# A change to a kernel

A Trainium2 kernel in raw Bass. Each change is traced through the code before it is run; then its result is given, and at the end why.

## The inputs

From the reference program:

~~~python
D_MODEL = 1024
BATCH = 1
SEQ = 256
DEPTH = 2
DEC_BATCH = 8
DEC_SEQ = 16
PAST_LEN = 512
CHUNK = 64
N_A_LAYERS = DEPTH // 2
N_B_LAYERS = DEPTH - N_A_LAYERS
RWKV_HEAD = 64
RWKV_HEADS = D_MODEL // RWKV_HEAD
DECAY_LORA = 64
AAA_LORA = 64
GATE_LORA = 128
GN_EPS = 64e-5
DIFF_HEADS = 8
DIFF_DH = D_MODEL // (2 * DIFF_HEADS)
ROT_DIM = DIFF_DH // 4
ROPE_THETA = 500000.0
Q_BLOCK = 128
SUBLN_EPS = 1e-5
PEER_HEADS = 8
PEER_KEYS = 128
PEER_EXPERTS = PEER_KEYS * PEER_KEYS
PEER_DKEY = 256
PEER_DHALF = PEER_DKEY // 2
PEER_TOPK = 16
PEER_ROWS = 64
DN_ALPHA = (2.0 * DEPTH) ** 0.25
DN_BETA = (8.0 * DEPTH) ** -0.25
LN_EPS = 1e-5
kernel_name = "yoco_rwkv7_diffattn_peer_stream_step"
F32 = jnp.float32
~~~

The reference program's inputs, by name, type and shape:

~~~text
x_prompt: float32 [1, 256, 1024]
x_sample: float32 [8, 16, 1024]
state_wkv: float32 [1, 8, 16, 64, 64]
state_shift: float32 [1, 8, 1, 1024]
cache_k: float32 [8, 512, 8, 2, 64]
cache_v: float32 [8, 512, 8, 128]
rwkv_mu: float32 [1, 6, 1024]
rwkv_w_rkv: float32 [1, 3, 1024, 1024]
rwkv_w0: float32 [1, 1024]
rwkv_w1: float32 [1, 1024, 64]
rwkv_w2: float32 [1, 64, 1024]
rwkv_a0: float32 [1, 1024]
rwkv_a1: float32 [1, 1024, 64]
rwkv_a2: float32 [1, 64, 1024]
rwkv_g1: float32 [1, 1024, 128]
rwkv_g2: float32 [1, 128, 1024]
rwkv_k_k: float32 [1, 1024]
rwkv_k_a: float32 [1, 1024]
rwkv_r_k: float32 [1, 16, 64]
rwkv_lnx_g: float32 [1, 1024]
rwkv_lnx_b: float32 [1, 1024]
rwkv_w_out: float32 [1, 1024, 1024]
w_kv: float32 [1024, 2048]
diff_w_q: float32 [1, 1024, 1024]
diff_lambda: float32 [1, 4, 64]
diff_subln_g: float32 [1, 128]
diff_w_o: float32 [1, 1024, 1024]
ln_mix_g: float32 [2, 1024]
ln_mix_b: float32 [2, 1024]
ln_ffn_g: float32 [2, 1024]
ln_ffn_b: float32 [2, 1024]
peer_w_query: float32 [2, 1024, 2048]
peer_sub_keys: float32 [2, 2, 128, 128]
peer_u: float32 [2, 16384, 1024]
peer_v: float32 [2, 16384, 1024]
~~~

## The kernel

This version passes the check below. Parts that the changes do not touch are left out, as marked.

~~~python
import math
from contextlib import ExitStack, contextmanager
import numpy as np
import concourse.bass as bass
from concourse import mybir
F32 = mybir.dt.float32
U32 = mybir.dt.uint32
I32 = mybir.dt.int32
ALU = mybir.AluOpType
ACT = mybir.ActivationFunctionType
AX = mybir.AxisListType
P = 128
D = 1024
KD = D // P
HALF = 512
SEQ = 256
DEC_BATCH, DEC_SEQ, PAST = 8, 16, 512
TILES = 3
TOK = TILES * P
L = 16
NCH = P // L
H, N = 16, 64
DH, DD = 8, 64
ROT = DD // 4
PH, PK, PTOP = 8, 128, 16
# ... lines 26 to 36 left out
    at, where = 0, {}
# ... lines 38 to 67 left out
class Signal:
# ... lines 69 to 72 left out
    def by(self, n=1):
        self.made += n
        return self.sem, n
    def at(self, n):
        return self.sem, self.base + n
    def last(self):
# ... lines 79 to 86 left out
    def sig(self, name):
        if name not in self.signals:
            self.signals[name] = Signal(self.ctx, self.nc, name)
        return self.signals[name]
# ... lines 91 to 98 left out
    before = [s.made for s in counted]
    if own is not None:
        base, made = own.base, own.made
        own.base, own.made = base + made + i * per, 0
# ... lines 103 to 105 left out
        own.base, own.made = base, made + per * times
# ... lines 107 to 109 left out
    def own(ins):
        ins.then_inc(*steps.by())
        eng.wait_ge(*steps.last())
# ... lines 113 to 119 left out
def rwkv_projections(core, io, buf):
    nc = core.nc
    ident = core.const("ident")
    with ExitStack() as ctx:
        def sb(name, shape, dt=F32):
            return ctx.enter_context(nc.sbuf_tensor(name, shape, dt))
# ... lines 126 to 156 left out
        with nc.Block() as block:
# ... lines 158 to 253 left out
            def _(dve):
# ... lines 255 to 266 left out
                for j, (m, i) in enumerate(PLAN):
                    if j >= 2:
                        dve.wait_ge(*mixed_used.at(j - 1))
                    for k in range(KD):
                        ins = dve.scalar_tensor_tensor(mixed[:, j % 2, k, :], dxT[:, k, :],
# ... lines 272 to 284 left out
def wkv_operands(core, io, buf, w, t):
# ... lines 286 to 288 left out
    with ExitStack() as ctx:
        def sb(name, shape, dt=F32):
            return ctx.enter_context(nc.sbuf_tensor(f"{name}_{t}", shape, dt))
# ... lines 292 to 297 left out
        loaded = "zakrvg"
# ... lines 299 to 304 left out
            def _(sp):
                for i, n in enumerate(loaded):
                    sp.dma_start(buf[n][:], core.spill["w" if n == "z" else n][t]).then_inc(*proj_in[i].by(16))
                for name in ("k_k", "k_a"):
                    sp.dma_start(vec[name][:], io["rwkv_" + name].broadcast_to([P, D])).then_inc(*vec_in.by(16))
                sp.dma_start(vec["r_k"][:], io["rwkv_r_k"].rearrange("a h n -> a (h n)").broadcast_to([P, D])).then_inc(*vec_in.by(16))
                sp.wait_ge(*proj_in[loaded.index("g")].at(16))
# ... lines 312 to 326 left out
            def _(pe):
                pe.wait_ge(*logd.at(1))
                _, incl = core.const("strict_incl")[:, 0:P], core.const("strict_incl")[:, P:]
                for out, ones in ((run, incl), (end, core.const("block"))):
                    for h in range(2):
                        mm = pe.matmul(out[:, h * HALF:(h + 1) * HALF], ones, z[:, h * HALF:(h + 1) * HALF])
                    mm.then_inc(*sums.by())
# ... lines 334 to 371 left out
def wkv_chunks(core, buf, w, t):
    nc = core.nc
    GH = 4
    ident = core.const("ident")
    token = {"A": buf["a"], "R": buf["r"], "B": w["B"], "K": buf["k"]}
    v = buf["v"]
    with ExitStack() as ctx:
        def sb(name, shape, dt=F32):
            return ctx.enter_context(nc.sbuf_tensor(f"{name}_{t}", shape, dt))
# ... lines 381 to 389 left out
        bank = [ctx.enter_context(nc.psum_tensor(f"bank{i}_{t}", [P, HALF], F32)) for i in range(8)]
# ... lines 391 to 399 left out
        with nc.Block() as block:
            @block.tensor
            def _(pe):
                for g in range(NG):
# ... lines 404 to 477 left out
                    for h in range(GH):
# ... lines 479 to 484 left out
                        pe.matmul(f[0:N, :], ident[0:N, 0:N], decay_diag[:, h].rearrange("p c n -> p (c n)"), start=False, stop=True).then_inc(*fp.by())
# ... lines 486 to 490 left out
            def _(act):
                for g in range(NG):
                    for h in range(GH):
# ... lines 494 to 496 left out
                        act.copy(feat[:, h].rearrange("k i t -> k (i t)"), bank[h][0:N, :]).then_inc(*feat_done.by())
                    for i, (dst, b) in enumerate(((m2t, 2), (m2, 3), (m4t, 5), (m4, 6), (m8t, 0))):
                        act.wait_ge(*pw.at(5 * g + i + 1))
                        act.copy(dst[:], quad(bank[b], P)).then_inc(*pw_done.by())
                    act.wait_ge(*y2.at(g + 1))
                    act.copy(w["Y2t"][:, g * GH:(g + 1) * GH, :], quad(bank[4], P)[0:N]).then_inc(*y2_done.by())
                    for h in range(GH):
                        act.wait_ge(*fp.at(GH * g + h + 1))
                        act.copy(w["Ft"][:, :, g * GH + h, :], bank[(5, 7)[h % 2]][0:N, :].rearrange("k (c n) -> k c n", n=N)).then_inc(*fp_done.by())
            @block.vector
            def _(dve):
                both = core.const("strict_incl").unsqueeze(1).broadcast_to([P, 2, 2 * P])
                for g in range(NG):
# ... lines 510 to 523 left out
                    for i, b in enumerate((4, 7, 1, 2)):
                        dve.wait_ge(*xp.at(4 * g + i + 1))
                        dve.wait_ge(*x_done.at(5 * g + i + 1))
                        dve.tensor_tensor(x[:, (i + 1) % 2], quad(bank[b], P), x[:, i % 2], ALU.add).then_inc(*x_done.by())
                    dve.wait_ge(*q1.at(g + 1))
                    dve.tensor_tensor(w["Q1t"][:, g * GH:(g + 1) * GH, :], quad(bank[3], P)[0:N], feat[:, :, 1, :], ALU.add).then_inc(*q1_done.by())
# ... lines 530 to 533 left out
            def _(pool):
                spread = core.const("chunk").unsqueeze(2).broadcast_to([P, NCH, N])
                for g in range(NG):
# ... lines 537 to 545 left out
                    for h in range(GH):
                        ins = pool.tensor_tensor(decay_diag[:, h], ident[0:N, 0:N].unsqueeze(1).broadcast_to([N, NCH, N]),
                                                 p_end[:, h, :].unsqueeze(2).broadcast_to([N, NCH, N]), ALU.mult)
                    ins.then_inc(*diag_done.by())
        core.end_stage()
def wkv_states(core, io, buf, w, t):
    nc = core.nc
    ident = core.const("ident")
# ... lines 554 to 557 left out
    with ExitStack() as ctx:
        def sb(name, shape, dt=F32):
            return ctx.enter_context(nc.sbuf_tensor(f"{name}_{t}", shape, dt))
        natural = sb("natural", [P, 2 if not sample else DEC_BATCH, H // 2, N])
        Yt = sb("Yt", [N, H, P])
        bank = [ctx.enter_context(nc.psum_tensor(f"sbank{i}_{t}", [P, HALF], F32)) for i in range(8)]
# ... lines 564 to 568 left out
        with nc.Block() as block:
            if sample:
                @block.sync
                def _(sp):
                    for b in range(DEC_BATCH):
                        sp.dma_start(natural[:, b], pairs(io["state_wkv"][0, b])).then_inc(*state_in.by(16))
                    for b in range(DEC_BATCH):
                        sp.wait_ge(*fin_done.at(b + 1))
                        sp.dma_start(pairs(io["wkv_s"][0, b]), natural[:, b]).then_inc(*fin_out.by(16))
                    sp.wait_ge(*fin_out.at(16 * DEC_BATCH))
            elif t == 1:
                @block.sync
                def _(sp):
                    sp.wait_ge(*fin_done.at(1))
                    sp.dma_start(pairs(io["wkv_p"][0, 0]), natural[:, 0]).then_inc(*fin_out.by(16))
                    sp.wait_ge(*fin_out.at(16))
            @block.tensor
            def _(pe):
# ... lines 587 to 591 left out
                if sample:
                    pe.wait_ge(*state_in.at(16 * DEC_BATCH))
# ... lines 594 to 601 left out
                    pe.wait_ge(*s_done.at(2 * DEC_BATCH))
# ... lines 603 to 632 left out
            def _(dve):
# ... lines 634 to 637 left out
                for c in range(NCH):
                    for half in range(2):
# ... lines 640 to 642 left out
                        dve.tensor_tensor(dst, bank[2 * (c % 2) + half][0:N, :].rearrange("k (h v) -> k h v", v=N), dst, ALU.add).then_inc(*step_done.by())
# ... lines 644 to 646 left out
                for q in range(4):
                    dve.wait_ge(*y_psum.at(q + 1))
                    dve.tensor_tensor(Yt[:, 4 * q:4 * q + 4, :], bank[q][0:N, :].rearrange("k (h t) -> k h t", t=P), w["Y2t"][:, 4 * q:4 * q + 4, :], ALU.add).then_inc(*y_sum.by())
            @block.scalar
            def _(act):
                if sample:
                    for n in range(2 * DEC_BATCH):
                        act.wait_ge(*s_psum.at(n + 1))
                        act.copy(St[:, n // 2, 8 * (n % 2):8 * (n % 2) + 8, :], bank[4 + n % 4][0:N, :].rearrange("k (h v) -> k h v", v=N)).then_inc(*s_done.by())
                for half in range(2):
                    act.wait_ge(*y_tok.at(half + 1))
                    act.copy(w["y"][:, half * HALF:(half + 1) * HALF], bank[4 + half][:]).then_inc(*y_tok_done.by())
                if t >= 1:
                    for b in range(DEC_BATCH if sample else 1):
                        act.wait_ge(*fin_psum.at(b + 1))
                        act.copy(natural[:, b].rearrange("p q k -> p (q k)"), bank[6 + b % 2][:]).then_inc(*fin_done.by())
# ... lines 663 to 673 left out
        def _(sp):
            for t in range(TILES):
                sp.dma_start(core.x_tok[:, t, :], row_tile(io["x_prompt"], io["x_sample"], t)).then_inc(*rows_back.by(16))
            sp.dma_start(gated[:], core.spill["g"].rearrange("t p d -> p t d")).then_inc(*rows_back.by(16))
            sp.wait_ge(*rows_back.at(16 * (TILES + 1)))
    core.end_stage()
def wkv_outputs(core, io, buf, w, t):
# ... lines 681 to 684 left out
    with ExitStack() as ctx:
        def sb(name, shape, dt=F32):
            return ctx.enter_context(nc.sbuf_tensor(f"{name}_{t}", shape, dt))
# ... lines 688 to 693 left out
            def _(sp):
                sp.dma_start(lnx_g[:], io["rwkv_lnx_g"].broadcast_to([P, D])).then_inc(*lnx_in.by(16))
                sp.dma_start(lnx_b[:], io["rwkv_lnx_b"].broadcast_to([P, D])).then_inc(*lnx_in.by(16))
                sp.wait_ge(*gated.at(1))
                sp.dma_start(core.spill["g"][t], gate).then_inc(*gated_out.by(16))
                sp.wait_ge(*gated_out.at(16))
            @block.scalar
            def _(act):
                act.wait_ge(*var_done.at(1))
                act.activation(rstd[:], var[:], ACT.Sqrt).then_inc(*rstd_done.by())
# ... lines 704 to 722 left out
def to_features(core, src, dst, name):
    nc = core.nc
    with ExitStack() as ctx:
        bank = [ctx.enter_context(nc.psum_tensor(f"tf{i}_{name}", [P, TOK], F32)) for i in range(4)]
        tf_psum, tf_act, tf_dve = core.sig("rows_psum"), core.sig("copied_act"), core.sig("copied_dve")
        with nc.Block() as block:
            @block.tensor
            def _(pe):
                for k in range(KD):
                    if k >= 4:
                        pe.wait_ge(*(tf_act, tf_dve)[k % 2].at((k - 4) // 2 + 1))
                    for t in range(TILES):
                        mm = pe.transpose(bank[k % 4][:, t * P:(t + 1) * P], src[:, t, k * P:(k + 1) * P], core.const("ident"))
                    mm.then_inc(*tf_psum.by())
            @block.scalar
            def _(act):
                for k in range(0, KD, 2):
                    act.wait_ge(*tf_psum.at(k + 1))
                    act.copy(dst[:, k, :], bank[k % 4][:]).then_inc(*tf_act.by())
            @block.vector
            def _(dve):
                for k in range(1, KD, 2):
                    dve.wait_ge(*tf_psum.at(k + 1))
                    dve.tensor_copy(dst[:, k, :], bank[k % 4][:]).then_inc(*tf_dve.by())
        core.end_stage()
def layer_norm_steps(core, dve, own, res, out, g, b, stats, mv, rstd, n):
    for half in range(2):
        ins = dve.bn_stats(stats[:, half, :], res[:, half * HALF:(half + 1) * HALF])
# ... lines 751 to 763 left out
def project_and_norm(core, io, actT, weight, layer, name):
    nc = core.nc
    with ExitStack() as ctx:
        def sb(name_, shape, dt=F32):
            return ctx.enter_context(nc.sbuf_tensor(f"{name_}_{name}", shape, dt))
# ... lines 769 to 778 left out
            def _(sp):
                for k in range(KD):
                    sp.dma_start(wt[:, k, :], weight[k * P:(k + 1) * P, :]).then_inc(*pn_w[k].by(16))
                sp.dma_start(g[:], io["ln_mix_g"][layer:layer + 1, :].broadcast_to([P, D])).then_inc(*pn_vec.by(16))
                sp.dma_start(b[:], io["ln_mix_b"][layer:layer + 1, :].broadcast_to([P, D])).then_inc(*pn_vec.by(16))
            @block.tensor
            def _(pe):
                for t in range(TILES):
                    for k in range(KD):
                        if t == 0:
                            pe.wait_ge(*pn_w[k].at(16))
                        for h in range(2):
                            mm = pe.matmul(acc[:, t, h * HALF:(h + 1) * HALF], actT[:, k, t * P:(t + 1) * P],
                                           wt[:, k, h * HALF:(h + 1) * HALF], start=(k == 0), stop=(k == KD - 1))
                    mm.then_inc(*pn_psum.by())
            @block.scalar
            def _(act):
                layer_norm_roots(core, act, mv, rstd)
            @block.vector
            def _(dve):
                own = in_order(dve, dve_steps)
                dve.wait_ge(*pn_vec.at(32))
                for t in range(TILES):
                    dve.wait_ge(*pn_psum.at(t + 1))
                    x = core.x_tok[:, t, :]
                    own(dve.scalar_tensor_tensor(res[:, t % 2], x, ALPHA, acc[:, t, :], ALU.mult, ALU.add))
                    layer_norm_steps(core, dve, own, res[:, t % 2], x, g[:], b[:], stats, mv, rstd, t + 1)
        core.end_stage()
def peer_scores(core, io, xT, scores, layer):
    nc = core.nc
    HC = 2 * PH
    with ExitStack() as ctx:
        def sb(name, shape, dt=F32):
            return ctx.enter_context(nc.sbuf_tensor(f"{name}_{layer}", shape, dt))
        RING, PAIR = 4, 2 * P
        wq = sb("wq", [P, RING, KD, PAIR])
        keys, keysT = sb("keys", [P, 2, P]), sb("keysT", [P, 2, P])
        qT = sb("qT", [P, HC, TOK])
        bank = [ctx.enter_context(nc.psum_tensor(f"pbank{i}_{layer}", [P, HALF], F32)) for i in range(8)]
        wq_in = [core.sig(f"loaded{i}") for i in range(RING)]
        keys_in, keys_psum, keys_done = core.sig("vectors_in"), core.sig("keysT_psum"), core.sig("keys_done")
        q_psum, q_done, s_psum, s_done = core.sig("rows_psum"), core.sig("rows_copied"), core.sig("s_psum"), core.sig("ps_done")
        with nc.Block() as block:
            @block.sync
            def _(sp):
                sp.dma_start(keys[:], io["peer_sub_keys"][layer].rearrange("c k d -> k c d")).then_inc(*keys_in.by(16))
                for i in range(PH):
                    if i >= RING:
                        sp.wait_ge(*q_psum.at(2 * (i - RING) + 2))
                    sp.dma_start(wq[:, i % RING], by_chunk(io["peer_w_query"][layer][:, i * PAIR:(i + 1) * PAIR])).then_inc(*wq_in[i % RING].by(16))
            @block.tensor
            def _(pe):
# ... lines 831 to 834 left out
                for m in range(HC):
                    if m % 2 == 0:
                        pe.wait_ge(*wq_in[m // 2 % RING].at(16 * (m // 2 // RING + 1)))
                    if m >= 3:
                        pe.wait_ge(*q_done.at(m - 2))
# ... lines 840 to 844 left out
                pe.wait_ge(*q_done.at(HC))
# ... lines 846 to 855 left out
            def _(act):
                act.wait_ge(*keys_psum.at(1))
                act.copy(keysT[:].rearrange("p c k -> p (c k)"), bank[7][:, 0:2 * P]).then_inc(*keys_done.by())
                for m in range(HC):
                    act.wait_ge(*q_psum.at(m + 1))
                    act.copy(qT[:, m, :], bank[m % 3][:, 0:TOK]).then_inc(*q_done.by())
                for n in range(TILES * HC // 4):
                    act.wait_ge(*s_psum.at(n + 1))
                    act.copy(scores[:, n // 4, 4 * (n % 4):4 * (n % 4) + 4, :].rearrange("p m k -> p (m k)"), bank[3 + n % 4][:]).then_inc(*s_done.by())
        core.end_stage()
def top16(dve, own, passed, values, places, source):
    dve.sem_inc(*passed.by())
    for n in range(len(source)):
        ins = dve.max(values[n][:, 0:8], source[n])
# ... lines 870 to 873 left out
    for n in range(len(source)):
        ins = dve.match_replace(source[n], values[n][:, 0:8], source[n], -3.0e38)
    own(ins)
    dve.sem_inc(*passed.by())
    for n in range(len(source)):
        ins = dve.max(values[n][:, 8:16], source[n])
    own(ins)
    dve.sem_inc(*passed.by())
    for n in range(len(source)):
        ins = dve.max_index(places[n][:, 8:16], values[n][:, 8:16], source[n])
    own(ins)
def peer_experts(core, io, scores, layer):
# ... lines 886 to 889 left out
    HC = 2 * PH
    TOPK_STEPS = 25
    u_rows, v_rows = (io[n].rearrange("l e d -> (l e) d") for n in ("peer_u", "peer_v"))
    with ExitStack() as ctx:
        def sb(name, shape, dt=F32):
            return ctx.enter_context(nc.sbuf_tensor(f"{name}_{layer}", shape, dt))
# ... lines 896 to 904 left out
        top, top_at = sb("top", [P, PH, PTOP]), sb("top_at", [P, PH, PTOP], U32)
# ... lines 906 to 927 left out
        with nc.Block() as block:
            @block.sync
            def _(sp):
                sp.dma_start(ln_g[:], io["ln_ffn_g"][layer:layer + 1, :].broadcast_to([P, D])).then_inc(*ln_in.by(16))
                sp.dma_start(ln_b[:], io["ln_ffn_b"][layer:layer + 1, :].broadcast_to([P, D])).then_inc(*ln_in.by(16))
# ... lines 933 to 957 left out
            def _(dve):
# ... lines 959 to 963 left out
                with dve.Fori(0, TILES) as t, turns(t, TILES, own=dve_steps, per=TOPK_STEPS,
# ... lines 965 to 990 left out
                    with dve.Fori(0, TURNS) as s, turns(s, TURNS, counted=(u_used, dots_done)):
                        for j in range(TURN):
                            dve.wait_ge(*u_in[j % RING].at(16 * (t * 2 * TURNS + s * 2 + j // RING + 1)))
                            dve.tensor_tensor_reduce(u_ring[:, j % RING, :], u_ring[:, j % RING, :], row[:], 1.0, 0.0,
                                                     ALU.mult, ALU.add, dots[:, j:j + 1]).then_inc(*u_used.by())
# ... lines 996 to 1012 left out
            def _(act):
                act.sem_inc(*ffn_done.by())
                with act.Fori(0, TILES) as t, turns(t, TILES, counted=(gate_exp, gelu_done, mix_now_done, diag_done, act_turns, ffn_done)):
                    act.wait_ge(*gate_arg.at(t + 1))
                    act.activation(gate[:], gate[:], ACT.Exp).then_inc(*gate_exp.by())
# ... lines 1018 to 1021 left out
                    with act.Fori(0, TURNS) as s, turns(s, TURNS, counted=(mix_now_done, diag_done, act_turns)):
                        act.copy(mix_now[:], mix[:, bass.ds(t * SLOTS + s * TURN, TURN)]).then_inc(*mix_now_done.by())
                        for j in range(TURN):
# ... lines 1025 to 1027 left out
                            act.activation(diag[:, j % DIAGS, :], core.const("ident"), ACT.Copy, scale=mix_now[:, j:j + 1]).then_inc(*diag_done.by())
# ... lines 1029 to 1032 left out
                    act.copy(ffn[:, bass.ds(t, 1)].rearrange("p o d -> p (o d)"), acc[:].rearrange("p a d -> p (a d)")).then_inc(*ffn_done.by())
# ... lines 1034 to 1054 left out
def attention_projections(core, io, xT, out):
    nc = core.nc
    weights = [("k", io["w_kv"][:, 0:D]), ("v", io["w_kv"][:, D:]), ("q", io["diff_w_q"][0])]
    with ExitStack() as ctx:
        RING = 12
        ring = ctx.enter_context(nc.sbuf_tensor("aw_ring", [P, RING, D], F32))
        rot = ctx.enter_context(nc.sbuf_tensor("rot", [P, 4, TILES, 2 * DH, ROT // 2], F32))
# ... lines 1062 to 1065 left out
        with nc.Block() as block:
            @block.sync
            def _(sp):
                for n in range(3 * KD):
                    if n >= RING:
                        sp.wait_ge(*aw_used.at(n - RING + 1))
                    sp.dma_start(ring[:, n % RING, :], weights[n // KD][1][n % KD * P:(n % KD + 1) * P, :]).then_inc(*aw_in[n % RING].by(16))
# ... lines 1073 to 1103 left out
            def _(act):
                for i, (n, _) in enumerate(weights):
                    for b in range(6):
                        act.wait_ge(*a_full.at(6 * i + b + 1))
                        act.copy(out[n][:, b // 2, (b % 2) * HALF:(b % 2 + 1) * HALF], acc[:, b, :]).then_inc(*a_free.by())
            @block.vector
            def _(dve):
                own = in_order(dve, dve_steps)
                angle = [core.const(n).rearrange("p (t r) -> p t r", t=TILES).unsqueeze(2).broadcast_to([P, TILES, 2 * DH, ROT // 2]) for n in ("cos", "sin")]
                for i, n in ((0, "k"), (2, "q")):
# ... lines 1114 to 1116 left out
                    for j, (src, f) in enumerate(((x1, 0), (x2, 1), (x1, 1), (x2, 0))):
                        ins = dve.tensor_tensor(rot[:, j], src, angle[f], ALU.mult)
                    own(ins)
                    dve.tensor_tensor(x1, rot[:, 0], rot[:, 1], ALU.subtract)
                    own(dve.tensor_tensor(x2, rot[:, 2], rot[:, 3], ALU.add))
                    dve.sem_inc(*rotated.by())
        core.end_stage()
def mixing_weight(core, io, neg_lam):
    nc = core.nc
    with ExitStack() as ctx:
# ... lines 1127 to 1130 left out
        with nc.Block() as block:
            @block.sync
            def _(sp):
                sp.dma_start(lp[:].rearrange("p a b d -> p (a b d)"), io["diff_lambda"].rearrange("a i d -> a (i d)").broadcast_to([P, 4 * DD])).then_inc(*lam_in.by(16))
            @block.scalar
            def _(act):
                act.wait_ge(*lam_dot.at(1))
                act.activation(dot[:], dot[:], ACT.Exp).then_inc(*lam_exp.by())
            @block.vector
            def _(dve):
                own = in_order(dve, dve_steps)
                dve.wait_ge(*lam_in.at(16))
                own(dve.tensor_tensor(prod[:], lp[:, :, 0, :], lp[:, :, 1, :], ALU.mult))
                own(dve.tensor_reduce(dot[:], prod[:], AX.X, ALU.add))
                dve.sem_inc(*lam_dot.by())
                dve.wait_ge(*lam_exp.at(1))
                own(dve.tensor_tensor(neg_lam[:], dot[:, 1:2], dot[:, 0:1], ALU.subtract))
                own(dve.tensor_scalar(neg_lam[:], neg_lam[:], -LAM_INIT, None, ALU.add))
        core.end_stage()
def prompt_attention(core, qT, kT, v_tok, oT, neg_lam):
    nc = core.nc
    SCALE = DD ** -0.5
    parts = (slice(0, P), slice(P, 3 * P))
    with ExitStack() as ctx:
        def sb(name, shape, dt=F32):
            return ctx.enter_context(nc.sbuf_tensor("pa_" + name, shape, dt))
        s, p = sb("s", [P, 2, 2, TOK]), sb("p", [P, 2, 2, TOK])
        top, low, tot = sb("top", [P, 2, 4]), sb("low", [P, 2, 4]), sb("tot", [P, 2, 4])
        attn, attnT = sb("attn", [P, 2, TOK]), sb("attnT", [P, 2, TOK])
        s_bank = [ctx.enter_context(nc.psum_tensor(f"pa_s{i}", [P, TOK], F32)) for i in range(4)]
        t_bank = [ctx.enter_context(nc.psum_tensor(f"pa_t{i}", [P, TOK], F32)) for i in range(2)]
        o_bank = [ctx.enter_context(nc.psum_tensor(f"pa_o{i}", [P, SEQ], F32)) for i in range(2)]
        sc, sm, top_done, p_done = core.sig("scores_psum"), core.sig("scores_masked"), core.sig("maxima"), core.sig("probs")
        attn_done, at_psum, at_done = core.sig("maps_mixed"), core.sig("mixedT_psum"), core.sig("mixedT")
        o_psum, o_done, dve_steps = core.sig("heads_psum"), core.sig("heads_out"), core.sig("dve_steps")
        with nc.Block() as block:
            @block.tensor
            def _(pe):
                def scores(h):
                    if h >= 2:
                        pe.wait_ge(*sm.at(2 * (h - 1)))
                    for c in range(2):
                        rows = slice(c * DD, (c + 1) * DD)
                        bank = s_bank[2 * (h % 2) + c]
                        pe.matmul(bank[:, parts[0]], qT[rows, h, 0:P], kT[rows, h, 0:P])
                        pe.matmul(bank[:, parts[1]], qT[rows, h, P:2 * P], kT[rows, h, 0:2 * P]).then_inc(*sc.by())
                scores(0)
                for h in range(DH):
                    if h + 1 < DH:
                        scores(h + 1)
                    pe.wait_ge(*attn_done.at(h + 1))
                    if h >= 2:
                        pe.wait_ge(*at_done.at(h - 1))
                    for i in range(3):
                        mm = pe.transpose(t_bank[h % 2][:, i * P:(i + 1) * P], attn[:, h % 2, i * P:(i + 1) * P], core.const("ident"))
                    mm.then_inc(*at_psum.by())
                    pe.wait_ge(*at_done.at(h + 1))
                    if h >= 2:
                        pe.wait_ge(*o_done.at(h - 1))
                    e = slice(h * P, (h + 1) * P)
                    pe.matmul(o_bank[h % 2][:, 0:P], v_tok[:, 0, e], attnT[:, h % 2, 0:P])
                    pe.matmul(o_bank[h % 2][:, P:], v_tok[:, 0, e], attnT[:, h % 2, P:2 * P], start=True, stop=False)
                    pe.matmul(o_bank[h % 2][:, P:], v_tok[:, 1, e], attnT[:, h % 2, 2 * P:], start=False, stop=True).then_inc(*o_psum.by())
            @block.scalar
            def _(act):
                def flush(h):
                    act.wait_ge(*at_psum.at(h + 1))
                    act.copy(attnT[:, h % 2, :], t_bank[h % 2][:]).then_inc(*at_done.by())
                    act.wait_ge(*o_psum.at(h + 1))
                    act.copy(oT[:, h, 0:SEQ], o_bank[h % 2][:]).then_inc(*o_done.by())
                for h in range(DH):
# ... lines 1202 to 1204 left out
                    for c in range(2):
                        for i in range(2):
                            j = 2 * c + i
                            act.activation(p[:, h % 2, c, parts[i]], s[:, h % 2, c, parts[i]], ACT.Exp, bias=low[:, h % 2, j:j + 1],
                                           scale=SCALE, accum_out=tot[:, h % 2, j:j + 1]).then_inc(*p_done.by())
                    if h >= 1:
                        flush(h - 1)
                flush(DH - 1)
            @block.vector
            def _(dve):
                own = in_order(dve, dve_steps)
                def combine(h):
                    dve.wait_ge(*p_done.at(4 * (h + 1)))
                    own(dve.reciprocal(tot[:, h % 2, :], tot[:, h % 2, :]))
                    own(dve.tensor_scalar(tot[:, h % 2, 2:4], tot[:, h % 2, 2:4], neg_lam[:, 0:1], None, ALU.mult))
                    if h >= 2:
                        dve.wait_ge(*at_psum.at(h - 1))
                    for i in range(2):
                        dve.tensor_scalar(attn[:, h % 2, parts[i]], p[:, h % 2, 1, parts[i]], tot[:, h % 2, 2 + i:3 + i], None, ALU.mult)
                    own(dve.tensor_copy(top[:, h % 2, 0:1], top[:, h % 2, 0:1]))
                    for i in range(2):
                        ins = dve.scalar_tensor_tensor(attn[:, h % 2, parts[i]], p[:, h % 2, 0, parts[i]], tot[:, h % 2, i:i + 1],
                                                       attn[:, h % 2, parts[i]], ALU.mult, ALU.add)
                    own(ins)
                    dve.sem_inc(*attn_done.by())
                for h in range(DH):
                    if h >= 2:
                        dve.wait_ge(*p_done.at(4 * (h - 1)))
                    for c in range(2):
                        dve.wait_ge(*sc.at(2 * h + c + 1))
                        dve.tensor_tensor(s[:, h % 2, c, :], s_bank[2 * (h % 2) + c][:], core.const("causal"), ALU.add).then_inc(*sm.by())
                    dve.wait_ge(*sm.at(2 * h + 2))
                    for c in range(2):
                        for i in range(2):
                            ins = dve.tensor_reduce(top[:, h % 2, 2 * c + i:2 * c + i + 1], s[:, h % 2, c, parts[i]], AX.X, ALU.max)
                    own(ins)
                    own(dve.tensor_scalar(low[:, h % 2, :], top[:, h % 2, :], -SCALE, None, ALU.mult))
                    dve.sem_inc(*top_done.by())
                    if h >= 1:
                        combine(h - 1)
                combine(DH - 1)
        core.end_stage()
def sample_attention(core, io, qT, kT, v_tok, oT, neg_lam):
    nc = core.nc
# ... lines 1249 to 1270 stand in the diff
        with nc.Block() as block:
            @block.sync
            def _(sp):
                for b in range(DEC_BATCH):
# ... lines 1275 to 1360 stand in the diff
                def keys(b):
# ... lines 1362 to 1368 stand in the diff
                    if b > 0:
                        dve.wait_ge(*p_done.at(4 * b))
# ... lines 1371 to 1378 stand in the diff
                    own(ins)
# ... lines 1380 to 1396 stand in the diff
    flat = oT[:].rearrange("p h t -> p (h t)")
    COLS = DH * TOK // HALF
    with ExitStack() as ctx:
        def sb(name, shape, dt=F32):
            return ctx.enter_context(nc.sbuf_tensor("hn_" + name, shape, dt))
        sq, inv, ones, gain = sb("sq", [P, DH * TOK]), sb("inv", [P, DH * TOK]), sb("ones", [P, P]), sb("gain", [P, 1])
        bank = [ctx.enter_context(nc.psum_tensor(f"hn_b{i}", [P, HALF], F32)) for i in range(COLS)]
        hn_in, hn_sq, hn_sum, hn_inv, hn_root = (core.sig(n) for n in ("vectors_in", "squares", "rows_psum", "inverses", "rows_copied"))
        dve_steps = core.sig("dve_steps")
        with nc.Block() as block:
            @block.sync
            def _(sp):
                sp.dma_start(gain[:], io["diff_subln_g"].rearrange("a (p e) -> (a p) e", e=1)).then_inc(*hn_in.by(16))
            @block.tensor
            def _(pe):
                for i in range(COLS):
                    pe.wait_ge(*hn_sq.at(i + 1))
                    pe.matmul(bank[i][:], ones[:], sq[:, i * HALF:(i + 1) * HALF]).then_inc(*hn_sum.by())
            @block.scalar
            def _(act):
                for i in range(COLS):
                    act.wait_ge(*hn_inv.at(i + 1))
                    cols = slice(i * HALF, (i + 1) * HALF)
                    act.activation(inv[:, cols], inv[:, cols], ACT.Sqrt).then_inc(*hn_root.by())
            @block.vector
            def _(dve):
                own = in_order(dve, dve_steps)
                own(dve.memset(ones[:], 1.0))
                for i in range(COLS):
                    cols = slice(i * HALF, (i + 1) * HALF)
                    dve.tensor_tensor(sq[:, cols], flat[:, cols], flat[:, cols], ALU.mult).then_inc(*hn_sq.by())
                dve.wait_ge(*hn_in.at(16))
                own(dve.tensor_scalar(gain[:], gain[:], 1.0 - LAM_INIT, None, ALU.mult))
                for i in range(COLS):
                    cols = slice(i * HALF, (i + 1) * HALF)
                    dve.wait_ge(*hn_sum.at(i + 1))
                    own(dve.tensor_scalar(inv[:, cols], bank[i][:], 1.0 / P, SUBLN_EPS, ALU.mult, ALU.add))
                    own(dve.reciprocal(inv[:, cols], inv[:, cols]))
                    dve.sem_inc(*hn_inv.by())
                for i in range(COLS):
# ... lines 1437 to 1440 left out
def attention(core, io):
    nc = core.nc
    with ExitStack() as ctx:
        def sb(name, shape, dt=F32):
            return ctx.enter_context(nc.sbuf_tensor("at_" + name, shape, dt))
        oT, qT, kT = (sb(n, [P, DH, TOK]) for n in ("oT", "qT", "kT"))
        v_tok, neg_lam = sb("v", [P, TILES, D]), sb("neg_lam", [P, 1])
        mixing_weight(core, io, neg_lam)
        with ExitStack() as proj:
            tok = {n: proj.enter_context(nc.sbuf_tensor("at_tok_" + n, [P, TILES, D], F32)) for n in "kq"}
            tok["v"] = v_tok
            xT = proj.enter_context(nc.sbuf_tensor("at_xT", [P, KD, TOK], F32))
            to_features(core, core.x_tok, xT, "at_x")
            attention_projections(core, io, xT, tok)
            to_features(core, tok["k"], kT, "at_k")
            to_features(core, tok["q"], qT, "at_q")
        prompt_attention(core, qT, kT, v_tok, oT, neg_lam)
        sample_attention(core, io, qT, kT, v_tok, oT, neg_lam)
        head_norm(core, io, oT)
        project_and_norm(core, io, oT, io["diff_w_o"][0], 1, "attention")
# ... lines 1461 to 1464 left out
        def _(sp):
            for t in range(TILES):
                sp.dma_start(row_tile(io["y_prompt"], io["y_sample"], t), core.x_tok[:, t, :]).then_inc(*y_out.by(16))
            sp.wait_ge(*y_out.at(16 * TILES))
    core.end_stage()
INS = ["x_prompt", "x_sample", "state_wkv", "state_shift", "cache_k", "cache_v",
# ... lines 1471 to 1475 left out
OUTS = {"y_prompt": (1, SEQ, D), "y_sample": (DEC_BATCH, DEC_SEQ, D),
        "wkv_p": (1, 1, H, N, N), "shift_p": (1, 1, 1, D),
        "cache_k_p": (1, SEQ, DH, 2, DD), "cache_v_p": (1, SEQ, DH, 2 * DD),
        "wkv_s": (1, DEC_BATCH, H, N, N), "shift_s": (1, DEC_BATCH, 1, D),
        "cache_k_s": (DEC_BATCH, DEC_SEQ, DH, 2, DD), "cache_v_s": (DEC_BATCH, DEC_SEQ, DH, 2 * DD)}
def program(nc, io, stages=99):
    with ExitStack() as ctx:
        core = Core(nc, ctx)
        core.where, width = constant_layout()
        core.constants = ctx.enter_context(nc.sbuf_tensor("constants_sb", [P, width], F32))
        core.spill = {n: nc.dram_tensor(f"spill_{n}", [TILES, P, D], F32, kind="Internal").ap() for n in "rkvwag"}
# ... lines 1487 to 1491 left out
        with ExitStack() as wkv:
            w = {"carry": wkv.enter_context(nc.sbuf_tensor("carry", [N, H, N], F32))}
            for t in range(TILES):
                with ExitStack() as per_tile:
                    def sb(name, shape):
                        return per_tile.enter_context(nc.sbuf_tensor(f"wkv_{name}_{t}", shape, F32))
# ... lines 1498 to 1513 left out
        core.x_tok = ctx.enter_context(nc.sbuf_tensor("x_tok", [P, TILES, D], F32))
        with ExitStack() as rwkv:
            gated = rwkv.enter_context(nc.sbuf_tensor("gated_wkv", [P, TILES, D], F32))
            mixT = rwkv.enter_context(nc.sbuf_tensor("mixT", [P, KD, TOK], F32))
# ... lines 1518 to 1530 left out
def peer(core, io, layer):
    with ExitStack() as ctx:
        scores = ctx.enter_context(core.nc.sbuf_tensor(f"scores_{layer}", [P, TILES, 2 * PH, PK], F32))
        with ExitStack() as feat:
            xT = feat.enter_context(core.nc.sbuf_tensor(f"peer_xT_{layer}", [P, KD, TOK], F32))
            to_features(core, core.x_tok, xT, f"peer{layer}")
            peer_scores(core, io, xT, scores, layer)
# ... lines 1538 to 1542 left out
    arrays, io = {}, {}
# ... lines 1544 to 1546 left out
        io[name] = nc.dram_tensor(f"in_{name}", a.shape, F32, kind="ExternalInput").ap()
# ... lines 1548 to 1551 left out
        io[name] = nc.dram_tensor(f"out_{name}", shape, F32, kind="ExternalOutput").ap()
# ... lines 1553 to 1555 left out
~~~

## The check

Each version is built for the chip and then run in the instruction-level simulator with its race detector on. The run must end, and the outputs must be finite and agree with the reference within bounds. A version can fail by a data race, a semaphore race, a deadlock, NaN or inf, wrong values, a read of memory that it has not written, or a refusal by the build. The simulator fills memory that was never written with NaN and refuses most reads of bytes that still belong to an earlier tile.

## Change 1, to the kernel above

~~~diff
--- before.py
+++ after.py
@@ -1249,22 +1249,23 @@
     SCALE = DD ** -0.5
     KT = PAST // P
     HQ = DH * DEC_SEQ
+    KEYS = PAST + P
     assert HQ == P
     ident = core.const("ident")
     with ExitStack() as ctx:
         def sb(name, shape, dt=F32):
             return ctx.enter_context(nc.sbuf_tensor("sa_" + name, shape, dt))
-        kc, vc = sb("kc", [P, 2, KT, D]), sb("vc", [P, 2, KT, D])
+        kc, vc = sb("kc", [P, 2, KT, D]), sb("vc", [P, 3, KT, D])
         kcT = sb("kcT", [P, DH, PAST])
-        q_own = sb("q_own", [P, DEC_BATCH, DH, HQ])
+        sT = sb("sT", [P, 2, KT + 1, HQ])
         sn = sb("sn", [P, 2, P])
-        p = sb("p", [P, 2, PAST + P])
-        attn, attnT = sb("attn", [P, PAST + P]), sb("attnT", [P, KT + 1, HQ])
+        p = sb("p", [P, 2, KEYS])
+        attn, attnT = sb("attn", [P, 2, KEYS]), sb("attnT", [P, KT + 1, HQ])
         top, low, tot, tot2 = sb("top", [P, 4]), sb("low", [P, 2]), sb("tot", [P, 4]), sb("tot2", [P, 2])
         bank = [ctx.enter_context(nc.psum_tensor(f"sa_b{i}", [P, HALF], F32)) for i in range(8)]
-        kc_in, vc_in = [core.sig(f"kc_in{i}") for i in range(2)], [core.sig(f"vc_in{i}") for i in range(2)]
-        q_zero, q_done = core.sig("sa_qz"), core.sig("sa_q")
+        kc_in, vc_in = [core.sig(f"loaded{i}") for i in range(2)], [core.sig(f"loaded{2 + i}") for i in range(3)]
         kt_psum, kt_act, kt_dve = core.sig("keysT_psum"), core.sig("copied_act"), core.sig("copied_dve")
+        scT, scT_done = core.sig("scoresT_psum"), core.sig("scoresT")
         sc, sn_done, low_done, p_done = core.sig("scores_psum"), core.sig("scores_masked"), core.sig("maxima"), core.sig("probs")
         attn_done, at_psum, at_done = core.sig("maps_mixed"), core.sig("mixedT_psum"), core.sig("mixedT")
         o_psum, o_done, dve_steps = core.sig("heads_psum"), core.sig("heads_out"), core.sig("dve_steps")
@@ -1275,86 +1276,108 @@
                     if b >= 2:
                         sp.wait_ge(*kt_psum.at(DH * (b - 1)))
                     sp.dma_start(kc[:, b % 2], io["cache_k"][b].rearrange("(j p) h c d -> p j (h c d)", p=P)).then_inc(*kc_in[b % 2].by(16))
-                    if b >= 2:
-                        sp.wait_ge(*o_psum.at(b - 1))
-                    sp.dma_start(vc[:, b % 2], io["cache_v"][b].rearrange("(j p) h e -> p j (h e)", p=P)).then_inc(*vc_in[b % 2].by(16))
-            @block.gpsimd
-            def _(pool):
-                pool.memset(q_own[:], 0.0).then_inc(*q_zero.by())
-                pool.wait_ge(*q_zero.at(1))
-                for h in range(DH):
-                    ins = pool.tensor_copy(q_own[:, :, h, h * DEC_SEQ:(h + 1) * DEC_SEQ],
-                                           qT[:, h, SEQ:TOK].rearrange("p (b s) -> p b s", s=DEC_SEQ))
-                ins.then_inc(*q_done.by())
+                    if b >= 3:
+                        sp.wait_ge(*o_psum.at(b - 2))
+                    sp.dma_start(vc[:, b % 3], io["cache_v"][b].rearrange("(j p) h e -> p j (h e)", p=P)).then_inc(*vc_in[b % 3].by(16))
             @block.tensor
             def _(pe):
-                def transposes(b):
+                def key_transposes(b):
                     pe.wait_ge(*kc_in[b % 2].at(16 * (b // 2 + 1)))
                     for h in range(DH):
                         n = b * DH + h
                         if n >= 2:
                             pe.wait_ge(*(kt_act, kt_dve)[n % 2].at(n // 2))
+                        if h < 2 and b >= 3:
+                            pe.wait_ge(*o_done.at(b - 2))
                         for j in range(KT):
                             mm = pe.transpose(bank[n % 2][:, j * P:(j + 1) * P], kc[:, b % 2, j, h * P:(h + 1) * P], ident)
                         mm.then_inc(*kt_psum.by())
-                transposes(0)
-                pe.wait_ge(*q_done.at(1))
-                for b in range(DEC_BATCH):
+                def scores(b):
                     pe.wait_ge(*kt_act.at(DH // 2 * (b + 1)))
                     pe.wait_ge(*kt_dve.at(DH // 2 * (b + 1)))
-                    if b > 0:
-                        pe.wait_ge(*p_done.at(4 * b))
-                        pe.wait_ge(*at_done.at(2 * b))
                     for c in range(2):
                         rows = slice(c * DD, (c + 1) * DD)
                         for h in range(DH):
-                            pe.matmul(bank[2 + c][:], q_own[rows, b, h, :], kcT[rows, h, :], start=(h == 0), stop=(h == DH - 1))
-                        for h in range(DH):
-                            mm = pe.matmul(bank[4 + c][:, 0:P], q_own[rows, b, h, :], kT[rows, h, SEQ:TOK], start=(h == 0), stop=(h == DH - 1))
-                        mm.then_inc(*sc.by())
-                    pe.wait_ge(*sc.at(2 * b + 2))
-                    if b + 1 < DEC_BATCH:
-                        transposes(b + 1)
+                            q = qT[rows, h, SEQ + b * DEC_SEQ:SEQ + (b + 1) * DEC_SEQ]
+                            for j in range(KT):
+                                pe.matmul(bank[2 + c][:, j * P + h * DEC_SEQ:j * P + (h + 1) * DEC_SEQ], kcT[rows, h, j * P:(j + 1) * P], q)
+                            mm = pe.matmul(bank[4 + c][:, h * DEC_SEQ:(h + 1) * DEC_SEQ], kT[rows, h, SEQ:TOK], q)
+                        mm.then_inc(*scT.by())
+                def turn_back(b):
+                    if b > 0:
+                        pe.wait_ge(*p_done.at(4 * b))
+                        pe.wait_ge(*sn_done.at(2 * b))
+                    for c in range(2):
+                        pe.wait_ge(*scT_done.at(4 * b + 2 * c + 2))
+                        for j in range(KT):
+                            pe.transpose(bank[6 + c][:, j * P:(j + 1) * P], sT[:, c, j, :], ident)
+                        pe.transpose(bank[4 + c][:, P:2 * P], sT[:, c, KT, :], ident).then_inc(*sc.by())
+                def values(b):
                     pe.wait_ge(*attn_done.at(b + 1))
+                    last = min(DH * (b + 2), DH * DEC_BATCH)
+                    pe.wait_ge(*kt_act.at(last // 2))
+                    pe.wait_ge(*kt_dve.at(last // 2))
+                    if b > 0:
+                        pe.wait_ge(*o_done.at(b))
                     for j in range(KT + 1):
-                        out = bank[6][:, j * P:(j + 1) * P] if j < KT else bank[4][:, 0:P]
-                        mm = pe.transpose(out, attn[:, j * P:(j + 1) * P], ident)
+                        out = bank[0][:, j * P:(j + 1) * P] if j < KT else bank[1][:, 0:P]
+                        mm = pe.transpose(out, attn[:, b % 2, j * P:(j + 1) * P], ident)
                     mm.then_inc(*at_psum.by())
                     pe.wait_ge(*at_done.at(2 * b + 2))
-                    pe.wait_ge(*vc_in[b % 2].at(16 * (b // 2 + 1)))
-                    if b > 0:
-                        pe.wait_ge(*o_done.at(b))
+                    pe.wait_ge(*vc_in[b % 3].at(16 * (b // 3 + 1)))
                     for h in range(DH):
                         q = slice(h * DEC_SEQ, (h + 1) * DEC_SEQ)
                         for j in range(KT + 1):
-                            v = vc[:, b % 2, j, h * P:(h + 1) * P] if j < KT else v_tok[:, 2, h * P:(h + 1) * P]
-                            mm = pe.matmul(bank[7][:, q], v, attnT[:, j, q], start=(j == 0), stop=(j == KT))
+                            v = vc[:, b % 3, j, h * P:(h + 1) * P] if j < KT else v_tok[:, 2, h * P:(h + 1) * P]
+                            mm = pe.matmul(bank[1][:, P + h * DEC_SEQ:P + (h + 1) * DEC_SEQ], v, attnT[:, j, q], start=(j == 0), stop=(j == KT))
                     mm.then_inc(*o_psum.by())
+                key_transposes(0)
+                for b in range(DEC_BATCH):
+                    if b > 0:
+                        pe.wait_ge(*scT_done.at(4 * b))
+                        pe.wait_ge(*sn_done.at(2 * b))
+                    scores(b)
+                    if b > 0:
+                        values(b - 1)
+                    turn_back(b)
+                    if b + 1 < DEC_BATCH:
+                        key_transposes(b + 1)
+                values(DEC_BATCH - 1)
             @block.scalar
             def _(act):
                 def keys(b):
                     for n in range(b * DH, (b + 1) * DH, 2):
                         act.wait_ge(*kt_psum.at(n + 1))
                         if b > 0:
-                            act.wait_ge(*sc.at(2 * b))
+                            act.wait_ge(*scT.at(2 * b))
                         act.copy(kcT[:, n % DH, :], bank[0][:]).then_inc(*kt_act.by())
+                def values(b):
+                    act.wait_ge(*at_psum.at(b + 1))
+                    act.copy(attnT[:, 0:KT, :].rearrange("p j q -> p (j q)"), bank[0][:]).then_inc(*at_done.by())
+                    act.copy(attnT[:, KT, :], bank[1][:, 0:P]).then_inc(*at_done.by())
+                    act.wait_ge(*o_psum.at(b + 1))
+                    act.copy(oT[:, :, SEQ + b * DEC_SEQ:SEQ + (b + 1) * DEC_SEQ], bank[1][:, P:2 * P].rearrange("p (h q) -> p h q", h=DH)).then_inc(*o_done.by())
                 keys(0)
                 for b in range(DEC_BATCH):
+                    for c in range(2):
+                        act.wait_ge(*scT.at(2 * b + c + 1))
+                        if b > 0:
+                            act.wait_ge(*sc.at(2 * b))
+                        act.copy(sT[:, c, 0:KT, :].rearrange("p j q -> p (j q)"), bank[2 + c][:]).then_inc(*scT_done.by())
+                        act.copy(sT[:, c, KT, :], bank[4 + c][:, 0:P]).then_inc(*scT_done.by())
+                    if b > 0:
+                        values(b - 1)
                     act.wait_ge(*low_done.at(b + 1))
                     if b > 0:
                         act.wait_ge(*attn_done.at(b))
                     for c in range(2):
-                        act.activation(p[:, c, 0:PAST], bank[2 + c][:], ACT.Exp, bias=low[:, c:c + 1], scale=SCALE,
+                        act.activation(p[:, c, 0:PAST], bank[6 + c][:], ACT.Exp, bias=low[:, c:c + 1], scale=SCALE,
                                        accum_out=tot[:, c:c + 1]).then_inc(*p_done.by())
                         act.activation(p[:, c, PAST:], sn[:, c, :], ACT.Exp, bias=low[:, c:c + 1], scale=SCALE,
                                        accum_out=tot[:, 2 + c:3 + c]).then_inc(*p_done.by())
                     if b + 1 < DEC_BATCH:
                         keys(b + 1)
-                    act.wait_ge(*at_psum.at(b + 1))
-                    act.copy(attnT[:, 0:KT, :].rearrange("p j q -> p (j q)"), bank[6][:]).then_inc(*at_done.by())
-                    act.copy(attnT[:, KT, :], bank[4][:, 0:P]).then_inc(*at_done.by())
-                    act.wait_ge(*o_psum.at(b + 1))
-                    act.copy(oT[:, :, SEQ + b * DEC_SEQ:SEQ + (b + 1) * DEC_SEQ], bank[7][:, 0:HQ].rearrange("p (h q) -> p h q", h=DH)).then_inc(*o_done.by())
+                values(DEC_BATCH - 1)
             @block.vector
             def _(dve):
                 own = in_order(dve, dve_steps)
@@ -1362,7 +1385,7 @@
                     for n in range(b * DH + 1, (b + 1) * DH, 2):
                         dve.wait_ge(*kt_psum.at(n + 1))
                         if b > 0:
-                            dve.wait_ge(*sc.at(2 * b))
+                            dve.wait_ge(*scT.at(2 * b))
                         dve.tensor_copy(kcT[:, n % DH, :], bank[1][:]).then_inc(*kt_dve.by())
                 keys(0)
                 for b in range(DEC_BATCH):
@@ -1371,8 +1394,8 @@
                     own_keys = core.const("own_stream")[:, 112 - DEC_SEQ * b:112 - DEC_SEQ * b + P]
                     for c in range(2):
                         dve.wait_ge(*sc.at(2 * b + c + 1))
-                        dve.tensor_tensor(sn[:, c, :], bank[4 + c][:, 0:P], own_keys, ALU.add).then_inc(*sn_done.by())
-                        dve.tensor_reduce(top[:, c:c + 1], bank[2 + c][:], AX.X, ALU.max)
+                        dve.tensor_tensor(sn[:, c, :], bank[4 + c][:, P:2 * P], own_keys, ALU.add).then_inc(*sn_done.by())
+                        dve.tensor_reduce(top[:, c:c + 1], bank[6 + c][:], AX.X, ALU.max)
                     dve.wait_ge(*sn_done.at(2 * b + 2))
                     for c in range(2):
                         ins = dve.tensor_reduce(top[:, 2 + c:3 + c], sn[:, c, :], AX.X, ALU.max)
@@ -1380,17 +1403,17 @@
                     own(dve.tensor_tensor(low[:], top[:, 0:2], top[:, 2:4], ALU.max))
                     own(dve.tensor_scalar(low[:], low[:], -SCALE, None, ALU.mult))
                     dve.sem_inc(*low_done.by())
-                    if b + 1 < DEC_BATCH:
-                        keys(b + 1)
                     dve.wait_ge(*p_done.at(4 * b + 4))
                     own(dve.tensor_tensor(tot2[:], tot[:, 0:2], tot[:, 2:4], ALU.add))
                     own(dve.reciprocal(tot2[:], tot2[:]))
                     own(dve.tensor_scalar(tot2[:, 1:2], tot2[:, 1:2], neg_lam[:, 0:1], None, ALU.mult))
-                    if b > 0:
-                        dve.wait_ge(*at_psum.at(b))
-                    own(dve.tensor_scalar(attn[:], p[:, 1, :], tot2[:, 1:2], None, ALU.mult))
-                    own(dve.scalar_tensor_tensor(attn[:], p[:, 0, :], tot2[:, 0:1], attn[:], ALU.mult, ALU.add))
+                    if b > 1:
+                        dve.wait_ge(*at_psum.at(b - 1))
+                    own(dve.tensor_scalar(attn[:, b % 2], p[:, 1, :], tot2[:, 1:2], None, ALU.mult))
+                    own(dve.scalar_tensor_tensor(attn[:, b % 2], p[:, 0, :], tot2[:, 0:1], attn[:, b % 2], ALU.mult, ALU.add))
                     dve.sem_inc(*attn_done.by())
+                    if b + 1 < DEC_BATCH:
+                        keys(b + 1)
         core.end_stage()
 def head_norm(core, io, oT):
     nc = core.nc
~~~

### Trace

1. Hunks, in order.
 - Allocations: `vc` goes from 2 to 3 slots. `q_own` goes and `sT` [P,2,5,128] comes. `attn` gets 2 slots. `kc_in`/`vc_in` use the names `loaded0..4`. `scT` and `scT_done` are new, and `q_zero` and `q_done` go.
 - sync: `vc` turns modulo 3 and waits on `o_psum.at(b - 2)`.
 - gpsimd: the block is removed.
 - tensor: it is split into `key_transposes` (banks 0, 1), `scores` (banks 2, 3 and 4, 5 columns 0:128), `turn_back` (banks 6, 7 and 4, 5 columns 128:256) and `values` (bank 0, bank 1 columns 0:128, outputs in bank 1 columns 128:256).
 - scalar: `values(b-1)` now stands in trip b, between the `sT` copies and the Exp.
 - vector: it reads the new banks, uses `attn[:, b % 2]`, and runs `keys(b+1)` last.

2. Space. `vc` adds 16384 bytes per partition, `attn` 2560 and `sT` 5120. `q_own` frees 32768. The total falls. PSUM keeps its eight banks.

3. Are shapes and meaning kept? In `scores`, the stationary operand `kcT[rows, h, j*P:(j+1)*P]` is [64,128] and the moving `q` is [64,16]. The output is [128 keys, 16] at column j*128+h*16. For h=7, j=3 that ends at 384+128=512, inside the bank. `sT[:, c, j, :]` is then [keys, h*16+s], and its transpose gives rows of h*16+s, which the softmax expects. The own keys go through `bank[4 + c][:, 0:P]` and slot KT. Every column that is read is written first. No matmul here accumulates, so a `start` that clears the bits of the bank loses nothing. c=0 and c=1 use different row tiles but different banks (2, 4 against 3, 5). Shapes agree.

4. Removed gpsimd block: its wait `q_zero.at(1)` and PE's wait `q_done.at(1)` go with it. `q` is read directly from `qT`, which an earlier stage filled. Nothing refers to the missing names.

5. Banks 2 to 5. PE before `scores(b)` waits for `scT_done.at(4 * b)` and `sn_done.at(2 * b)`. At b=1 that means four ScalarE copies and two VectorE adds are complete. In `turn_back(0)`, c=0 waits for `scT_done` 2, after the copies of banks 2 and 4, and then writes bank 4 columns 128:256. ScalarE may be reading banks 3 and 5 then, which are different banks. c=1 waits for 4 before it writes bank 5. Those waits cover both engines.

6. Banks 6 and 7. `turn_back(b)` waits for `p_done.at(4 * b)`. The Exp waited for `low_done`, which follows the reduces of those banks through `own(ins)`. `sT` is overwritten only after `sc.at(2 * b)`, which follows the transposes that read it. Covered.

7. `kcT`. Both `keys(b)` wait for `scT.at(2 * b)`, so the scores of b-1 have finished reading. `scores(b)` waits for both copy counts at 4(b+1). Correct for b=0 (4), b=3 (16) and b=7 (32).

8. DMA slots. `vc` for b=3 reuses slot 0 and waits for `o_psum` 1, the end of `values(0)`. b=7 waits for 5, the end of `values(4)`, whose slot is 1 = 7%3. The readers wait for `16 * (b // 3 + 1)`: b=3 needs 32 and b=7 needs 48. These match.

9. Can it deadlock? PE trip 1: `scores(1)` needs `keys(1)` on ScalarE and VectorE. These follow the Exp and the combine of b=0, which need only `turn_back(0)`. `values(0)` needs `attn_done` 1, which VectorE gives before its `keys(1)`. ScalarE trip 1 copies `sT`, then serves `values(0)`. PE in `key_transposes(2)` needs VectorE's `keys(2)`, which follows `p_done` 8, which needs `turn_back(1)`, already issued. On SP, `vc` 3 waits for `o_psum` 1 from PE trip 1, and `kc` 4 is needed only at the end of trip 3. The final `values(7)` has `last` = 64, so it waits for 32 on each count. No cycle appears.

10. `attn` and `attnT`. VectorE at b=2 overwrites slot 0 after `at_psum.at(1)`. At b=7 it waits for 6, the transposes of batch 5, slot 1. `attnT` for batch b is rewritten after ScalarE has waited for `o_psum` of b-1. Both hold.

11. Banks 0 and 1 carry two uses. Going into `values(b)`, PE waits for every key copy up to 8(b+2) blocks and for `o_done.at(b)`. At b=0 both key counts are 8, covering `key_transposes(1)`. Inside it, `at_done.at(2 * b + 2)` precedes the output matmuls. The way in is protected.

12. Going out: is ScalarE's read of the outputs finished before key transposes overwrite bank 1? The only added wait is
 `if h < 2 and b >= 3: pe.wait_ge(*o_done.at(b - 2))`.
 PE trip 1 issues `scores(1)`, `values(0)`, `turn_back(1)`, `key_transposes(2)`. `values(0)` leaves its result in `bank[1][:, P:2P]`. ScalarE reads it with `act.copy(oT..., bank[1][:, P:2 * P]...)`, which brings `o_done` to 1. In `key_transposes(2)`, b=2, so the `b >= 3` branch is skipped. At h=1, n=17, bank 1 is written in columns 0:512, the same 128:256 among them.

13. Could another wait imply `o_done` 1 there?
 - n=17 waits for `kt_dve.at(8)`, the copies of `keys(0)` and `keys(1)`, which `values(0)` had already required.
 - n=16 waits for `kt_act.at(8)`, from ScalarE trip 0.
 - `turn_back(1)` waits for `p_done` 4, `sn_done` 2, and `scT_done` 6 and 8. ScalarE makes the last two before it enters `values(0)`.
 - `kc_in[0].at(32)` depends on `kt_psum.at(8)`, long past.
 - `kt_act.at(9)`, which does follow the output copy on ScalarE, is first waited for at n=18, after the write.
 None closes it.

14. Later trips: `key_transposes(3)` waits for `o_done` 1, which `values(1)` had already waited for, but the outputs of `values(1)` need 2. `key_transposes(7)` waits for 5 where 6 is needed. The count is one short everywhere, so the wait adds nothing. Bank 0 is safe, as PE itself waited for `at_done`.

15. Effect: a TensorE write and a ScalarE read of the same bytes of bank 1 have no order between them. The Trainium skill's page on PSUM says that two engines on the same bank and quadrant at once raise `PSUM_COLLISION`, and the chip does not arbitrate. About ten transposes of `turn_back(1)` and four of h=0 stand between, so the read would probably win in time, but time is not an order. A detector based on semaphores reports the pair.

16. Weighing: space, shapes, slots and progress all hold. The missing order on bank 1 is present on every schedule, first at `key_transposes(2)`, h=1. Wrong values would need the write actually to overtake the copy, which is less likely. The forecast is a data race on PSUM bank 1.

Verdict before the run: it fails with a data race (chance of passing: 5 in 100).

### Result

The version failed with a data race.

~~~text
PsumBankConflict: PSUM bank conflict (core 0): Activation READ(sa_b1) and the earlier PE WRITE(sa_b1) both use PSUM bank 1, partitions 0-31, and nothing orders them: the earlier instruction is PE instruction #4702 and engine Activation is only synchronized with PE instructions through #4684.
Prior Instruction I-8492 :  PE Matmult out=[dt.float32@sa_b1_set+384:[[512, 128], [1, 128]]] in=[dt.float32@constants_sb_set:[[1344, 128], [1, 128]], dt.float32@sa_kc_set+3200:[[8192, 128], [1, 128]]] start_tensor_calc=True stop_tensor_calc=True is_transpose=True tile_size=(128, 128) tile_position=(0, 0)  update:S[keysT_psum]++1
Current Instruction I-9728 : ACT TensorCopy wait:S[heads_psum]>=9 out=[dt.float32@at_oT_set+256:[[3072, 128], [384, 8], [1, 16]]] in=[dt.float32@sa_b1_set+128:[[512, 128], [1, 128]]]  update:S[heads_out]++1
~~~

## Trying a fix

Step 12 found it, and step 14 gave the short count. `heads_psum>=9` is count 1 above the earlier stage's eight. PE #4702 writes `sa_b1` at 384 from `sa_kc` 3200 (slot 0, j=3, h=1), in `key_transposes(2)`. A repair must wait for `o_done` b-1 from b=2.

~~~diff
--- before.py
+++ after.py
@@ -1288,6 +1288,6 @@
                         if n >= 2:
                             pe.wait_ge(*(kt_act, kt_dve)[n % 2].at(n // 2))
-                        if h < 2 and b >= 3:
-                            pe.wait_ge(*o_done.at(b - 2))
+                        if h < 2 and b >= 2:
+                            pe.wait_ge(*o_done.at(b - 1))
                         for j in range(KT):
                             mm = pe.transpose(bank[n % 2][:, j * P:(j + 1) * P], kc[:, b % 2, j, h * P:(h + 1) * P], ident)
~~~

Before `key_transposes(b)` the latest outputs are those of `values(b - 2)`, whose copy brings `o_done` to b-1, so bank 1 is read before it is overwritten, up to b=7 with count 6. The new risk is a deadlock. ScalarE reaches that copy before its Exp and `keys(b)`, and needs only PE work already issued, so no cycle forms. The other banks recount as ordered; a second fault hidden by the first is the remaining doubt. Chance of passing: 91 in 100.

The patched version passed the check.

The passing run confirms that `o_done.at(b - 1)` from b=2 orders the output copy before bank 1 is rewritten, and that no deadlock or second fault shows; the patched version was not run on a chip. The patch cures the fault. It keeps `h < 2`, so h=0, which writes only bank 0, waits as well: that overlap is given up, and the h=1 wait then adds nothing.

## Why change 1 failed

The deciding rule, in the message and on the Trainium skill's PSUM page, is that accesses by two engines to one bank and quadrant need an order. The chip does not arbitrate: overlap raises `PSUM_COLLISION` and can corrupt the read, and a late copy would read transposed keys. Before the change the outputs had `bank[7]` to themselves, guarded by `o_done.at(b)`. How often timing would expose the fault was not run.

The trace in hindsight. The forecast was right. Steps 12 and 13 decided it: b=2 skips the branch, and none of the waits up to n=17 follows the output copy on ScalarE. Step 15's ten plus four transposes, with the four of h=1, fit the instruction numbers: 4684 + 18 = 4702. The message names the PE write as the earlier instruction, so this run gives no support to the guess in steps 15 and 16 that the read would probably come first. Step 14's shortfall recounts correctly. The pass of the patched version supports the closures on space, slots, banks 2 to 7 and progress in the simulator. Step 4 leans on the earlier `to_features` stage for `qT` being complete.

To carry over. When an output moves into a PSUM bank that another loop also writes, count the reader's completion wait from the newest output left there, at the first trip where both uses meet. Here that is `o_done.at(b - 1)` from b=2. Another wait that follows the same read serves as well, as `kt_act.at(9)` would if it stood before the write at n=17.
